# Mixed transformer layers: gated FFN, convolution branch, memory attention, normalised projections

A Trainium2 kernel in raw Bass, and a series of changes to it. Each change is traced through the code, then its result is given.

The kernel runs layers over 256 token rows of width 1024, with fp32 products built from high and low float32r parts that `lin_A` and `lin_B` multiply on the tensor engine. Weights stream on the sync queue into a ring of raw slots, are split into `whi` and `wlo`, and are consumed in the order of `plan` through `next_slot`. Eight PSUM banks hold the sums; the scalar and vector engines evacuate them, and GpSimd does small SBUF work. `P.op` gives each counted instruction a semaphore increment and returns a token, and `P.wait` makes an engine wait for a token. The list `free[b]` holds the tokens of the last readers of bank `b`, which `take(b)` makes the tensor engine wait for before the bank is written again.

## The inputs

The reference program's inputs, by name, type and shape:

~~~text
x: float32 [1, 256, 1024]
mem: float32 [1, 256, 1024]
positions: int32 [1, 256]
ffn1_norm_g: float32 [2, 1024]
ffn1_w_gate: float32 [2, 1024, 2816]
ffn1_w_up: float32 [2, 1024, 2816]
ffn1_w_down: float32 [2, 2816, 1024]
mix_norm_g: float32 [2, 1024]
mem_norm_g: float32 [2, 1024]
w_mem_kv: float32 [2, 1024, 512]
mem_q_norm_g: float32 [2, 64]
mem_k_norm_g: float32 [2, 64]
w_o: float32 [2, 1024, 1024]
ffn2_norm_g: float32 [2, 1024]
ffn2_w_gate: float32 [2, 1024, 2816]
ffn2_w_up: float32 [2, 1024, 2816]
ffn2_w_down: float32 [2, 2816, 1024]
a_w_in: float32 [1, 1024, 1792]
a_dw_kernel: float32 [1, 31, 1, 768]
a_dw_bias: float32 [1, 768]
a_ln_g: float32 [1, 768]
a_ln_b: float32 [1, 768]
kv_norm_g: float32 [1024]
w_kv: float32 [1024, 1536]
k_norm_g: float32 [64]
b_w_in: float32 [1, 1024, 1024]
b_q_norm_g: float32 [1, 64]
norm_pre_2: float32 [1, 1024]
norm_post_2: float32 [1, 1024]
w_in_2: float32 [1, 1024, 6664]
b_if_2: float32 [1, 8]
conv_qk_2: float32 [1, 4, 1024]
lambda_qk_2: float32 [1, 4, 64]
norm_a_2: float32 [1, 512]
norm_b_2: float32 [1, 512]
w_a_2: float32 [1, 512, 1024]
w_b_2: float32 [1, 512, 1024]
w_out_2: float32 [1, 1024, 1024]
~~~

## The kernel

This version passes the check below. Parts that the changes do not touch are left out, as marked.

~~~python
from contextlib import ExitStack
import concourse.bass as bass
import numpy as np
from concourse import mybir
F32 = mybir.dt.float32
F32R = mybir.dt.float32r
BF16 = mybir.dt.bfloat16
I32 = mybir.dt.int32
ALU = mybir.AluOpType
ACT = mybir.ActivationFunctionType
AX = mybir.AxisListType.X
D = 1024
S = 256
FF = 2816
NEG = -1.0e30
EPS = 1e-6
NDG = 16
CONV_PE = (1, 3, 5)
CONV_DVE = (0, 2, 4)
SLOT = 1024
RAW, SPLIT, AHEAD = 7, 5, 4
def wide(ap, axis, n):
    v = ap.unsqueeze(axis)
    shape = list(v.shape)
    shape[axis] = n
    return v.broadcast_to(shape)
def rows128(row):
    return row.partition_broadcast(128)
class Program:
    def __init__(self, nc, ctx):
        self.nc, self.ctx = nc, ctx
        self.engines = {"pe": nc.tensor, "act": nc.scalar, "dve": nc.vector, "pool": nc.gpsimd, "sp": nc.sync}
        self.sems, self.counts = {}, {}
        self.seen = {e: {} for e in self.engines}
    def sem(self, name):
        if name not in self.sems:
            self.sems[name] = self.ctx.enter_context(self.nc.semaphore(name))
            self.counts[name] = 0
        return self.sems[name]
    def op(self, eng, fn, *waits, sem=None, by=1):
        self.wait(eng, *waits)
        name = f"{eng}_{sem}" if sem else f"{eng}_done"
        s = self.sem(name)
        self.counts[name] += by
        fn().then_inc(s, by)
        return (name, self.counts[name])
    def quiet(self, eng, fn, *waits):
        self.wait(eng, *waits)
        fn()
    def wait(self, eng, *waits):
        for w in waits:
            if w is None:
                continue
            name, n = w
            if self.seen[eng].get(name, 0) >= n:
                continue
            self.seen[eng][name] = n
            s = self.sems[name]
            self.engines[eng].wait_ge(s, n)
def program(nc, A, out, dbg=None):
    with ExitStack() as ctx:
        build(nc, ctx, A, out, dbg or {})
def build(nc, ctx, A, out, dbg):
    P = Program(nc, ctx)
    pe, act, dve, pool = nc.tensor, nc.scalar, nc.vector, nc.gpsimd
    def sb(name, shape, dt=F32, c=ctx):
        return c.enter_context(nc.sbuf_tensor(name, shape, dt))
    psum = ctx.enter_context(nc.psum_tensor("psum", [128, 8, 512], F32))
    bank = [psum[:, i, :] for i in range(8)]
    free = [[] for _ in range(8)]
    def V(fn, *w, sem=None):
        return P.op("dve", fn, *w, sem=sem)
    def C(fn, *w, sem=None):
        return P.op("act", fn, *w, sem=sem)
    def G(fn, *w, sem=None):
        return P.op("pool", fn, *w, sem=sem)
    def T(fn, *w, sem=None):
        return P.op("pe", fn, *w, sem=sem)
    def MM(o, l, r, start, stop, *w):
        P.quiet("pe", lambda: pe.matmul(o, l, r, start=start, stop=stop, skip_group_check=True), *w)
    def MMi(o, l, r, start, stop, *w):
        return T(lambda: pe.matmul(o, l, r, start=start, stop=stop, skip_group_check=True), *w)
    def take(b):
        P.wait("pe", *free[b])
        free[b] = []
# ... lines 86 to 110 left out
    def slots_A(w, K, c0, n=256):
        for k in range(0, K, 4):
            plan.append((w, k, min(4, K - k), c0, n))
    def slots_B(w, K, c0, n):
        kk = SLOT // n
        for k in range(0, K, kk):
            plan.append((w, k, kk, c0, n))
# ... lines 118 to 120 left out
    def at_slot(ahead, f):
        hooks.setdefault(state["used"] + ahead, []).append(f)
    def view(t, j, nk, n):
        return t[:, j, 0:nk * n].rearrange("p (k n) -> p k n", k=nk)
    loaded = []
    def load_weights(i):
        while state["dma"] <= min(i, len(plan) - 1):
            j = state["dma"]
            w, k0, nk, c0, n = plan[j]
            if j >= RAW:
                P.wait("sp", lo_done[j - RAW])
            src = w[k0 * 128:(k0 + nk) * 128, c0:c0 + n].rearrange("(k p) n -> p k n", p=128)
            dst = view(raw, j % RAW, nk, n)
            loaded.append(P.op("sp", lambda: nc.sync.dma_start(dst, src), sem=f"w{j % RAW}", by=16))
            state["dma"] += 1
# ... lines 136 to 150 left out
    class Slot:
        pass
    def next_slot(key):
        i = state["used"]
        for f in hooks.pop(i, []):
            f()
        assert plan[i][1:] == key, (plan[i], key)
        split_to(i + AHEAD)
        s = Slot()
        s.hi = view(whi, i % SPLIT, key[1], key[3])
        s.lo = view(wlo, i % SPLIT, key[1], key[3])
        s.th, s.tl = hi_done[i], lo_done[i]
        state["used"] += 1
        return s
    def lin_A(x, w, K, c0, b):
        return run(lin_A_steps(x, w, K, c0, b))
    def lin_A_steps(x, w, K, c0, b):
        take(b)
        for k0 in range(0, K, 4):
            m = min(4, K - k0)
            s = next_slot((k0, m, c0, 256))
            for k in range(m):
                kc = k0 + k
                for j in range(2):
                    o = bank[b][:, j * 256:(j + 1) * 256]
                    hi = s.hi[:, k, j * 128:(j + 1) * 128]
                    lo = s.lo[:, k, j * 128:(j + 1) * 128]
                    last = kc == K - 1 and j == 1
                    MM(o, hi, x[0][:, kc, :], kc == 0 and j == 0, False, s.th, x[2][kc][0])
                    MM(o, hi, x[1][:, kc, :], False, False, x[2][kc][1])
                    P.wait("pe", s.tl)
                    if k == m - 1 and j == 1:
                        t = T(lambda: pe.matmul(o, lo, x[0][:, kc, :], start=False, stop=last,
                                                skip_group_check=True), sem="w")
                    else:
                        MM(o, lo, x[0][:, kc, :], False, last)
            pe_done.append(t)
            yield t
    tail_done = [[None, None], [None, None]]
    def lin_B(x, w, K, c0, n, banks, tail=0):
        kk = SLOT // n if n >= 64 else K
        for tt in range(2):
            for b in banks[tt]:
                take(b)
        for k0 in range(0, K - tail, kk):
            s = next_slot((k0, kk, c0, n))
            P.wait("pe", s.th)
            for k in range(kk):
                kc = k0 + k
                P.wait("pe", x[2][kc][0], x[2][kc][1])
                for tt in range(2):
                    jobs = []
                    for xi, wi in ((0, 0), (1, 0), (0, 1)):
                        for j, b in enumerate(banks[tt]):
                            jobs.append((xi, wi, j, b))
                    for i, (xi, wi, j, b) in enumerate(jobs):
                        w0, w1 = j * 512, min(n, (j + 1) * 512)
                        o = bank[b][:, 0:w1 - w0]
                        l = x[xi][:, kc, tt * 128:(tt + 1) * 128]
                        r = (s.lo if wi else s.hi)[:, k, w0:w1]
                        st = kc == 0 and xi == 0 and wi == 0
                        sp_ = kc == K - 1 and wi == 1
                        if wi:
                            P.wait("pe", s.tl)
                        if k == kk - 1 and tt == 1 and i == len(jobs) - 1:
                            t = T(lambda o=o, l=l, r=r, sp_=sp_: pe.matmul(
                                o, l, r, start=False, stop=sp_, skip_group_check=True), sem="w")
                        else:
                            MM(o, l, r, st, sp_)
            pe_done.append(t)
            yield t
        ss = [next_slot((k, 1, c0, n)) for k in range(K - tail, K)]
        for tt in range(2 if tail else 0):
            for j, b in enumerate(banks[tt]):
                w0, w1 = j * 512, (j + 1) * 512
                for k, s in zip(range(K - tail, K), ss):
                    l = [x[i][:, k, tt * 128:(tt + 1) * 128] for i in range(2)]
                    MM(bank[b][:], l[0], s.hi[:, 0, w0:w1], False, False, s.th, x[2][k][0])
                    MM(bank[b][:], l[1], s.hi[:, 0, w0:w1], False, False, x[2][k][1])
                    t = MMi(bank[b][:], l[0], s.lo[:, 0, w0:w1], False, k == K - 1, s.tl)
                tail_done[tt][j] = t
    def run(g):
        t = None
        for t in g:
            pass
        return t
    def load(dst, src, *w, slow=False, eng="sp"):
        n = state.setdefault("loads", 0)
        state["loads"] += 1
        q = nc.sync if eng == "sp" else nc.scalar
        return P.op(eng, lambda: q.dma_start(dst, src, allow_slow_non_contiguous=slow), *w, sem=f"l{n}", by=16)
    t = G(lambda: pool.memset(ident[:], 0.0))
    t_ident = G(lambda: pool.affine_select(out=ident[:], in_=ident[:], compare_op=ALU.not_equal, fill=1.0,
                                           base=0, pattern=[[-1, 128]], channel_multiplier=1), t)
    t = G(lambda: pool.memset(ones[:], 1.0))
    t_ones = t
    t_ln1 = G(lambda: pool.memset(ln1[:], 1.0 / 768))
    t_upper = G(lambda: pool.affine_select(out=upper[:], in_=ones[:], compare_op=ALU.is_ge, fill=0.0,
                                           base=0, pattern=[[1, 128]], channel_multiplier=-1), t)
    t_identb = G(lambda: pool.tensor_copy(identb[:], ident[:]), t_ident)
    t = G(lambda: pool.memset(maskb[:], 0.0))
    t_mask = G(lambda: pool.affine_select(out=maskb[:], in_=maskb[:], compare_op=ALU.is_ge, fill=NEG,
                                          base=0, pattern=[[-1, 128]], channel_multiplier=1), t)
    t_half = G(lambda: pool.memset(mhalf[:], -0.5))
    t = None
    for tt in range(2):
        ti = G(lambda tt=tt: pool.iota(kTm[0][:, 0, :], pattern=[[1, S]], base=-128 * tt, channel_multiplier=-1,
                                       allow_small_or_imprecise_dtypes=True), t)
        for h in range(4):
            c = 8.0 * 2.0 ** (-2 * (h + 1))
            t = G(lambda tt=tt, h=h, c=c: pool.tensor_scalar(alib[:, tt, h, :], kTm[0][:, 0, :], c, None, ALU.mult), ti)
    t_alib = G(lambda: pool.affine_select(out=alib[:, 0], in_=alib[:, 0], compare_op=ALU.is_ge, fill=NEG, base=0,
                                          pattern=[[0, 4], [-1, S]], channel_multiplier=1), t)
# ... lines 264 to 266 left out
    row_free = [None, None]
    def rstd_of(ss, rs, n, t, width=1):
        t = G(lambda: pool.tensor_scalar(rs, ss, 1.0 / n, EPS, ALU.mult, ALU.add), t)
        return G(lambda: pool.tensor_tensor(rs, rs, mhalf[:, 0:width], ALU.pow), t)
    class Norm:
        pass
# ... lines 273 to 290 left out
    def norm(b, ahead=(2, 3)):
        N = Norm()
# ... lines 293 to 314 left out
        def two():
            for tt in range(2):
                t = MMi(bank[b][:, 128 + tt * 128:256 + tt * 128], ones[:], diag[:, tt, :], True, True, N.td[tt])
            st_["dgfree"] = t
            N.t_row = C(lambda: act.copy(N.row, bank[b][:, 128:384]), t, row_free[N.i])
            free[b] = [N.t_row]
        at_slot(ahead[0], one)
        at_slot(ahead[1], two)
        return N
    def to_T(src_of, n_chunks, dst, d0, ready, banks, tt, skip=0):
        res = []
        for i, c in enumerate(range(0, n_chunks, 4)):
            m = min(4, n_chunks - c)
            b = banks[i % len(banks)]
            take(b)
            P.wait("pe", t_ident, *ready)
            for j in range(m):
                f = lambda b=b, j=j, c=c: pe.transpose(bank[b][:, j * 128:(j + 1) * 128], src_of(c + j), ident[:])
                if j == m - 1:
                    t = T(f)
                else:
                    P.quiet("pe", f)
            src = bank[b][:, 0:m * 128].rearrange("p (k n) -> p k n", k=m)
            oh = dst[0][:, d0 + c:d0 + c + m, tt * 128:(tt + 1) * 128]
            ol = dst[1][:, d0 + c:d0 + c + m, tt * 128:(tt + 1) * 128]
            th = C(lambda oh=oh, src=src: act.copy(oh, src), t)
            tl = V(lambda oh=oh, ol=ol, src=src: dve.tensor_tensor(ol, src, oh.bitcast(F32), ALU.subtract), th)
            free[b] = [th, tl]
            for k in range(m):
                dst[2][d0 + c + k] = [th, tl]
            res += [th, tl]
        last_T[0] = t
        return res
    last_T = [None]
    def from_rows(src, ready, g, tg, dst, banks, rs, xg, xfree):
        r = [None, None]
        for tt in range(2):
            c, t = rs[tt]
            r[tt] = V(lambda: dve.scalar_tensor_tensor(out=xg[:, tt, :], in0=src[:, tt, :], scalar=c, in1=g,
                                                       op0=ALU.mult, op1=ALU.mult), t, tg, ready, xfree)
        P.wait("act", xfree)
        for tt in range(2):
            to_T(lambda c: xg[:, tt, c * 128:(c + 1) * 128], 8, dst, 0, [r[tt]], banks[tt], tt)
        return last_T[0]
    def row_stats(src, ready, junk, jfree, c0):
        r = []
        for tt in range(2):
            s = small[:, c0 + 2 * tt:c0 + 2 * tt + 1]
            o = small[:, c0 + 2 * tt + 1:c0 + 2 * tt + 2]
            t = C(lambda: act.activation(junk[:, tt, :], src[:, tt, :], ACT.Square, accum_out=s), ready, jfree)
            r.append((o, rstd_of(s, o, D, t)))
        return r
    def add_h(p, b, t, scale, N, targets, tmp, tmpfree):
# ... lines 368 to 371 left out
        else:
            o = tmp.rearrange("p (a b) -> p a b", a=2)
            src = bank[b][:].rearrange("p (a b) -> p a b", a=2)
            t = V(lambda: dve.scalar_tensor_tensor(out=o, in0=src, scalar=scale, in1=wide(N.row, 1, 2),
                                                   op0=ALU.mult, op1=ALU.mult), t, N.t_row)
            free[b] = [t]
            row_free[N.i] = t
            t = V(lambda: dve.tensor_tensor(pair, tmp, pair, ALU.add), t, h_done[p])
        h_done[p] = t
        prep(p, targets)
    def ffn(wg, wu, wd, x, N, gT, targets):
# ... lines 383 to 385 left out
        for p in range(FF // 256):
            bg, bu = (0, 1) if p % 2 == 0 else (2, 3)
            t1 = lin_A(x, wg, 8, p * 256, bg)
            t2 = lin_A(x, wu, 8, p * 256, bu)
            r, s, q = gr[:, p % 2, :], gr[:, p % 2, :], pr[:, p % 2, :]
            tr = V(lambda: dve.tensor_tensor(r.rearrange("p (a b) -> p a b", a=2),
                                             bank[bg][:].rearrange("p (a b) -> p a b", a=2), wide(N.row, 1, 2),
                                             ALU.mult), t1, N.t_row, *sgf[p % 2])
            free[bg] = [tr]
            ts = C(lambda: act.activation(s, r, ACT.Silu), tr, *sgf[p % 2])
            tm = V(lambda: dve.tensor_tensor(q, s, bank[bu][:], ALU.mult), ts, t2, *sgf[p % 2])
            free[bu] = [tm]
            oh = gh[:, 2 * p:2 * p + 2, :].rearrange("p a b -> p (a b)")
            ol = gl[:, 2 * p:2 * p + 2, :].rearrange("p a b -> p (a b)")
            th = C(lambda: act.copy(oh, q), tm)
            tl = V(lambda: dve.tensor_tensor(ol, q, oh.bitcast(F32), ALU.subtract), th)
            sgf[p % 2] = [ts, th, tl]
            gt_[2 * p] = gt_[2 * p + 1] = [th, tl]
        x_last = pe_done[-1]
        targets = [(gi, xx, x_last if f is None else f) for gi, xx, f in targets]
        for p in range(4):
            t = lin_A((gh, gl, gt_), wd, 22, p * 256, 4 + p)
            add_h(p, 4 + p, t, 0.5, N, targets, sqb_tmp(p), None)
        return x_last
    def sqb_tmp(p):
        return htmp[:, p % 2, :]
    def head_rms(src, nh, c0, g, tg, dst, ready, sq, mid=lambda: None):
        ss = small[:, c0:c0 + nh]
        rs = small[:, c0 + 16:c0 + 16 + nh]
        v = src.rearrange("p (h d) -> p h d", d=64)
        o = dst.rearrange("p (h d) -> p h d", d=64)
        q = sq.rearrange("p (h d) -> p h d", d=64)
        t = V(lambda: dve.tensor_tensor(q, v, v, ALU.mult), *ready)
        t = V(lambda: dve.reduce_sum(ss, q, AX), t)
        t = rstd_of(ss, rs, 64, t, nh)
        mid()
        t = V(lambda: dve.tensor_tensor(o, v, wide(rs, 2, 64), ALU.mult), t)
        return V(lambda: dve.tensor_tensor(o, o, wide(g, 1, nh), ALU.mult), t, tg)
    def padded_T(src_of, n, dst, c0, tt, ready, b):
        take(b)
        P.wait("pe", t_ident, *ready)
        for j in range(n):
            t = T(lambda: pe.transpose(bank[b][:, j * 128:(j + 1) * 128], src_of(j), ident[:]))
        for e in range(2):
            q = slice(64 * e, 64 * e + 64)
            src = bank[b][q, 0:n * 128].rearrange("p (k n) -> p k n", k=n)
            o = dst[q, 2 * c0 + e:2 * (c0 + n):2, tt * 128:(tt + 1) * 128]
            t = C(lambda: act.copy(o, src), t)
        free[b] = [t]
        return t
    def plain_T(src_of, n, dst_of, ready, b, eng="act"):
        take(b)
        P.wait("pe", t_ident, *ready)
        for j in range(n):
            f = lambda j=j: pe.transpose(bank[b][:, j * 128:(j + 1) * 128], src_of(j), ident[:])
            if j == n - 1:
                t = T(f)
            else:
                P.quiet("pe", f)
        src = bank[b][:, 0:n * 128].rearrange("p (k n) -> p k n", k=n)
        if eng == "act":
            t = C(lambda: act.copy(dst_of, src), t)
        else:
            t = V(lambda: dve.tensor_copy(dst_of, src), t)
        free[b] = [t]
        return t
    def attend(jobs, pbuf, ptbuf, att, sbase, banks, vbank):
        n = len(jobs)
        st = [dict() for _ in jobs]
        pf, ptf = [None] * 3, [None] * 2
        done = []
        def scores(i):
            tt, causal, heads, oc, ready = jobs[i]
            kw = 128 * (tt + 1) if causal else 256
            b = banks[i % 2]
            take(b)
            take(b + 1)
            P.wait("pe", *ready)
            ps = psum[:, b:b + 2, 0:kw]
            for h, (qT, kT, vv) in enumerate(heads):
# ... lines 466 to 536 left out
    def dump(name, ap, *w):
        if name in dbg:
            t = load(dbg[name], ap, *w)
            dumps.append(t)
            for e in ("dve", "act", "pe", "pool"):
                P.wait(e, t)
    dumps = []
    DA = {k: A[k] for k in A}
    def plan_ffn(which, l):
        for p in range(FF // 256):
            slots_A(DA[which + "_w_gate"][l], 8, p * 256)
            slots_A(DA[which + "_w_up"][l], 8, p * 256)
        for p in range(4):
            slots_A(DA[which + "_w_down"][l], 22, p * 256)
# ... lines 551 to 584 left out
    LOWB = [[0, 1], [2, 3]]
# ... lines 586 to 612 left out
    for p in range(4):
# ... lines 614 to 621 left out
        h_done[p] = t
        prep(p, [(0, X0, None)])
        if p == 0:
            split_to(0)
    N = norm(5)
# ... lines 627 to 631 left out
    def run_ffn(which, l, x, N, targets):
        c = ExitStack()
        gh = sb(f"gh{which}{l}", [128, 22, S], F32R, c)
        gl = sb(f"gl{which}{l}", [128, 22, S], F32R, c)
        gr = sb(f"gr{which}{l}", [128, 2, 512], F32, c)
        pr = sb(f"pr{which}{l}", [128, 2, 512], F32, c)
        r = ffn(DA[which + "_w_gate"][l], DA[which + "_w_up"][l], DA[which + "_w_down"][l], x, N,
                (gh, gl, gr, pr), targets)
        c.close()
        return r
    rsm = []
    def mem_stats():
        rsm.extend(row_stats(mem, t_mem, xg0, None, 24))
    def mem_first():
        t = from_rows(mem, t_mem, gn[:], t_gn0, X1, [[4, 5], [6, 7]], rsm, xg0, None)
        rsm.append(load(gn[:], rows128(A["mem_norm_g"][1]), t))
    at_slot(12, mem_stats)
    at_slot(16, mem_first)
    x0_last = run_ffn("ffn1", 0, X0, N, [(1, X0, None)])
    N = norm(4)
    dump("h1", hT[:], *h_done)
    mx = ExitStack()
    hc = sb("hc", [128, 6, 30 + S], F32, mx)
    cv = sb("cv", [128, 6, S], F32, mx)
    rows = sb("rows", [34, 768], F32, mx)
    taps = sb("taps", [128, 6, 34], F32, mx)
    sg = sb("sgm", [128, 2, 512], F32, mx)
    gr = sb("grm", [128, 2, 512], F32, mx)
    qm = sb("qm", [128, 2, 256], F32, mx)
    sq = sb("sqm", [128, 2, 256], F32, mx)
    qTm = sb("qTm", [128, 4, S], F32, mx)
    att = sb("attm", [128, 2, 256], F32, mx)
    scr = sb("scrm", [128, 5, 512], F32, mx)
    pbuf, ptbuf = scr[:, 0:3, :], scr[:, 3:5, :]
    xg = scr[:, 0:4, :].rearrange("p (t a) b -> p t (a b)", t=2)
    dgs = sb("dgs", [128, NDG, 128], F32, mx)
    ffn_last = pe_done[-1]
    for e in ("act", "dve", "pool"):
        P.wait(e, ffn_last)
    tr_ = [load(rows[0:31, :], A["a_dw_kernel"][0].rearrange("k a c -> k (a c)"), eng="act"),
           load(rows[31:32, :], A["a_dw_bias"], eng="act"), load(rows[32:33, :], A["a_ln_g"], eng="act"),
           load(rows[33:34, :], A["a_ln_b"], eng="act")]
    tz = G(lambda: pool.memset(hc[:, :, 0:30], 0.0))
    tzq = G(lambda: pool.memset(qTm[:], 0.0))
    def load_taps():
        take(7)
        P.wait("pe", t_ident, *tr_)
        for c in range(6):
            t = T(lambda: pe.transpose(bank[7][:, c * 34:(c + 1) * 34], rows[:, c * 128:(c + 1) * 128],
                                       ident[0:34, 0:34]))
        st_["taps"] = V(lambda: dve.tensor_copy(taps[:].rearrange("p a b -> p (a b)"), bank[7][:, 0:204]), t)
        free[7] = [st_["taps"]]
    at_slot(3, load_taps)
    hcs = []
    dgt = []
    def diags(upto):
        while len(dgt) < min(upto, 31 * len(CONV_PE)):
            i = len(dgt)
            c, k = CONV_PE[i // 31], i % 31
            w = dgfree[i - NDG] if i >= NDG else None
            if i % 3 == 2:
                dgt.append(G(lambda: pool.tensor_scalar(dgs[:, i % NDG, :], ident[:], taps[:, c, k:k + 1], None,
                                                        ALU.mult), st_["taps"], w))
            else:
                dgt.append(C(lambda: act.activation(dgs[:, i % NDG, :], ident[:], ACT.Copy, scale=taps[:, c, k:k + 1]),
                             st_["taps"], w))
    dgfree = []
    def conv_dve(cs):
        for c2 in range(0, len(cs), 2):
# ... lines 701 to 715 left out
    def conv_pe(cs, b):
        for c in cs:
            take(b)
            P.wait("pe", hcs[c // 2], tz)
            for k in range(31):
# ... lines 721 to 724 left out
                if k % 4 == 3:
                    yield
            tcv[c] = C(lambda: act.activation(cv[:, c, :], bank[b][:, 0:S], ACT.Identity, bias=taps[:, c, 31:32]), t)
            free[b] = [tcv[c]]
            yield
    def some(gen, n):
        for _ in range(n):
            next(gen, None)
    tcv = [None] * 6
    cd = conv_dve(CONV_DVE)
    sgf = [None, None]
    for p in range(3):
        ba, bg = (0, 1) if p % 2 == 0 else (2, 3)
        t1 = lin_A(X0, ain, 8, p * 256, ba)
        t2 = lin_A(X0, ain, 8, 768 + p * 256, bg)
        if p == 0:
            P.wait("pool", st_["taps"])
        r = gr[:, p % 2, :].rearrange("p (a b) -> p a b", a=2)
        s_ = sg[:, p % 2, :].rearrange("p (a b) -> p a b", a=2)
        b3 = lambda b: bank[b][:].rearrange("p (a b) -> p a b", a=2)
        tr = V(lambda: dve.tensor_tensor(r, b3(bg), wide(N.row, 1, 2), ALU.mult), t2, N.t_row, sgf[p % 2])
        free[bg] = [tr]
        ts = C(lambda: act.activation(s_, r, ACT.Sigmoid), tr, sgf[p % 2])
        ta = V(lambda: dve.tensor_tensor(r, b3(ba), wide(N.row, 1, 2), ALU.mult), ts, t1)
        free[ba] = [ta]
        row_free[N.i] = ta
        tm = V(lambda: dve.tensor_tensor(hc[:, 2 * p:2 * p + 2, 30:30 + S], s_, r, ALU.mult), ta, tz)
        sgf[p % 2] = tm
        hcs.append(tm)
        if p:
            some(cd, 10)
    diags(NDG)
    cp = conv_pe(CONV_PE, 7)
    tq = run(lin_B(X0, ain, 8, 1536, 256, [[5], [6]]))
    x0_last = tq
    tqs = []
    for tt in range(2):
        t = C(lambda: act.activation(qm[:, tt, :], bank[5 + tt][:, 0:256], ACT.Copy, scale=N.col[tt]), tq, N.t_col)
        free[5 + tt] = [t]
        tqs.append(t)
    some(cd, 8)
    tmk, tmv = [[], []], [[], []]
    def mem_kv(l, x, bk, each, mid, between):
        for t in lin_B(x, DA["w_mem_kv"][l], 8, 0, 512, bk):
            each()
        for tt in range(2):
            b = bk[tt][0]
            t2 = C(lambda: act.copy(mkv[l][:, tt, :], bank[b][:]), t)
            free[b] = [t2]
            tmv[l].append(t2)
            tmk[l].append(head_rms(mkv[l][:, tt, 0:256], 4, 32 + 64 * tt, hg[:, 2 + l, :], thg[2 + l],
                                   mkv[l][:, tt, 0:256], [t2], sq[:, tt, :], mid))
        between()
        tmk[l] = [plain_T(lambda j: mkv[l][:, tt, j * 128:(j + 1) * 128], 2,
                          kTm[l][:, :, tt * 128:(tt + 1) * 128], [t3], bk[tt][0]) for tt, t3 in enumerate(tmk[l])]
    tqn = []
    def q_heads():
        for tt in range(2):
            yield
            tqn.append(head_rms(qm[:, tt, :], 4, 32 + 64 * tt, hg[:, 0, :], thg[0], qm[:, tt, :], [tqs[tt]],
                                sq[:, tt, :], lambda: some(cd, 3)))
            some(cd, 1)
    qh = q_heads()
    def kv0_step():
        some(cd, 2)
        next(qh, None)
    mem_kv(0, X1, [[4], [5]], kv0_step, lambda: some(cd, 3), lambda: some(cp, 8))
    x1_last = pe_done[-1]
    P.wait("dve", x0_last)
    from_rows(mem, t_mem, gn[:], rsm[2], X0, LOWB, rsm, xg, None)
    some(cp, 8)
    def mem_jobs(l, qTp, ready, oc0):
        jobs = []
        for tt in range(2):
            for c in range(2):
                heads = []
                for h in range(2):
                    heads.append((lambda tt, c=c, h=h: qTp[:, 2 * c + h, tt * 128:(tt + 1) * 128],
                                  lambda kw, c=c: kTm[l][:, c, :],
                                  lambda k, c=c, h=h: mkv[l][:, k, 256 + (2 * c + h) * 64:256 + (2 * c + h + 1) * 64]))
                jobs.append((tt, False, heads, oc0 + c * 128, ready + tmk[l] + tmv[l]))
        return jobs
    tqT = []
    for tt in range(2):
        tqT.append(padded_T(lambda j: qm[:, tt, j * 128:(j + 1) * 128], 2, qTm, 0, tt, [tqn[tt], tzq], 6))
    for t in attend(mem_jobs(0, qTm, tqT, 0), pbuf, ptbuf, att, 160, [0, 2, 4, 6], 5):
        some(cd, 6)
        some(cp, 3)
    tatt = t
    some(cd, 500)
    some(cp, 500)
    XS = X1
    P.wait("act", x1_last)
    P.wait("dve", x1_last)
    for tt in range(2):
        to_T(lambda c: att[:, tt, c * 128:(c + 1) * 128], 2, XS, 6, [tatt], [tt], tt)
    take(2)
    take(3)
    for c in range(6):
        t = MMi(bank[2][:, 0:S], ln1[:], cv[:, c, :], c == 0, c == 5, t_ln1, tcv[c])
    gm = lin_B(X0, DA["w_mem_kv"][1], 8, 0, 512, [[4], [5]])
    next(gm)
    hcv = hc[:, :, 0:S]
    for c in range(6):
        u = V(lambda: dve.tensor_tensor(cv[:, c, :], cv[:, c, :], bank[2][:, 0:S], ALU.subtract), t, tcv[c])
        ts = C(lambda: act.activation(hcv[:, c, :], cv[:, c, :], ACT.Square), u)
        for tt in range(2):
            t2 = MMi(bank[3][:, 4 * tt:4 * tt + 4], hcv[:, c, tt * 128:(tt + 1) * 128], ones[:, 0:4],
                     c == 0 and tt == 0, c == 5, ts)
    free[2] = [u]
    next(gm)
    var, rst = small[:, 24:26], small[:, 26:28]
    t2 = V(lambda: dve.tensor_scalar(var, bank[3][:, 0:8:4], 1.0 / 768, EPS, ALU.mult, ALU.add), t2)
    t2 = G(lambda: pool.tensor_tensor(rst, var, mhalf[:, 0:2], ALU.pow), t2)
    td = [V(lambda: dve.tensor_scalar(diag[:, tt, :], ident[:], rst[:, tt:tt + 1], None, ALU.mult), t2,
            st_["dgfree"]) for tt in range(2)]
    for tt in range(2):
        t3 = MMi(bank[3][:, 128 + tt * 128:256 + tt * 128], ones[:], diag[:, tt, :], True, True, td[tt])
    st_["dgfree"] = t3
    for c in range(6):
        u3 = V(lambda: dve.tensor_tensor(cv[:, c, :], cv[:, c, :], bank[3][:, 128:384], ALU.mult), t3)
        t4 = C(lambda: act.activation(cv[:, c, :], cv[:, c, :], ACT.Silu, bias=taps[:, c, 33:34],
                                      scale=taps[:, c, 32:33]), u3)
        t5 = C(lambda: act.copy(XS[0][:, c, :], cv[:, c, :]), t4)
        t6 = V(lambda: dve.tensor_tensor(XS[1][:, c, :], cv[:, c, :], XS[0][:, c, :].bitcast(F32), ALU.subtract), t5)
        XS[2][c] = [t5, t6]
    free[3] = [u3]
    for tg_ in gm:
        pass
    x0_last = pe_done[-1]
    dump("prim", cv[:], t4)
    dump("mo", att[:], tatt)
    for p in range(4):
        t = lin_A(XS, DA["w_o"][0], 8, p * 256, p)
        if p == 0:
            for tt in range(2):
                t2 = C(lambda: act.copy(mkv[1][:, tt, :], bank[4 + tt][:]), tg_)
                free[4 + tt] = [t2]
                tmv[1].append(t2)
                t3 = head_rms(mkv[1][:, tt, 0:256], 4, 32 + 64 * tt, hg[:, 3, :], thg[3],
                              mkv[1][:, tt, 0:256], [t2], sq[:, tt, :])
                tmk[1].append((tt, t3))
        if p == 1:
            tmk[1] = [plain_T(lambda j: mkv[1][:, tt, j * 128:(j + 1) * 128], 2,
                              kTm[1][:, :, tt * 128:(tt + 1) * 128], [t3], 6) for tt, t3 in tmk[1]]
        add_h(p, p, t, 1.0, None, [(2, X0, x0_last)], None, None)
    x1_last = pe_done[-1]
    N = norm(4)
# ... lines 873 to 875 left out
    for e in ("dve", "act"):
        P.wait(e, x1_last, ("act_done", P.counts["act_done"]) if e == "dve" else ("dve_done", P.counts["dve_done"]),
               *dumps)
    x0_last = run_ffn("ffn2", 0, X0, N, [(3, X1, x1_last), (4, X0, None)])
    N = norm(4)
    dump("h3", hT[:], *h_done)
# ... lines 882 to 896 left out
    N = norm(7)
# ... lines 898 to 921 left out
    t_cs = C(lambda: act.activation(cs[:], ang[:], ACT.Sin), t)
    def rope(x, tt, nh, tmp, t):
        v = x.rearrange("p (h d) -> p h d", d=64)
        x1, x2 = v[:, :, 0:8], v[:, :, 8:16]
        co = wide(cs[:, tt, 0, :], 1, nh)
        si = wide(cs[:, tt, 1, :], 1, nh)
        m = [tmp[:, i, :].rearrange("p (h d) -> p h d", d=8) for i in range(4)]
        for o, a, b in ((m[0], x1, co), (m[1], x2, si), (m[2], x2, co), (m[3], x1, si)):
            u = V(lambda: dve.tensor_tensor(o, a, b, ALU.mult), t, t_cs)
        V(lambda: dve.tensor_tensor(x1, m[0], m[1], ALU.subtract), u)
        return V(lambda: dve.tensor_tensor(x2, m[2], m[3], ALU.add), u)
# ... lines 933 to 944 left out
    tzq = G(lambda: pool.memset(qT[:], 0.0))
    def out_rows(dst, b, n, c, t, tc, eng):
        if eng == "act":
            u = C(lambda: act.activation(dst, bank[b][:, 0:n], ACT.Copy, scale=c), t, tc)
        else:
            u = V(lambda: dve.tensor_scalar(dst, bank[b][:, 0:n], c, None, ALU.mult), t, tc)
        free[b] = [u]
        return u
    BQ = [[0, 1], [2, 3]]
    BV = [[4, 5], [6, 0]]
    KB = [[4, 5], [6, 0]]
# ... lines 956 to 958 left out
    BQ = [[1, 2], [3, 4]]
# ... lines 960 to 972 left out
    BV = [[5, 6], [7, 0]]
# ... lines 974 to 1026 left out
    N = norm(6)
# ... lines 1028 to 1033 left out
    N = norm(4)
# ... lines 1035 to 1066 left out
    def load_ctap():
        take(5)
        P.wait("pe", t_crow)
        for c in range(8):
            t = T(lambda: pe.transpose(bank[5][:, c * 4:(c + 1) * 4], crow[:, c * 128:(c + 1) * 128], ident[0:4, 0:4]))
        st_["ctap"] = V(lambda: dve.tensor_copy(ctap[:].rearrange("p a b -> p (a b)"), bank[5][:, 0:32]), t)
        free[5] = [st_["ctap"]]
        st_["pf0"] = t
# ... lines 1075 to 1090 left out
    def scaled(o, b, t, q=slice(0, 128)):
        return V(lambda: dve.tensor_tensor(o, bank[b][q, :].rearrange("p (a n) -> p a n", a=2),
                                           wide(N.row[q], 1, 2), ALU.mult), t, N.t_row)
# ... lines 1094 to 1113 left out
    s = next_slot((0, 8, 4608, 8))
    P.wait("pe", s.th, s.tl)
    for tt in range(2):
        b = 5 + tt
# ... lines 1118 to 1129 left out
    for c in range(4):
        b = c
        t = lin_A(X0, win, 8, c * 256, b)
        if c < 2:
            for e in range(2):
                q = slice(64 * e, 64 * e + 64)
                u = scaled(aq[q, 4 * c + e:4 * c + e + 3:2, :], b, t, q)
                P.wait("dve", tzq)
        else:
            u = scaled(ak[:, 2 * c - 4:2 * c - 2, :], b, t)
# ... lines 1140 to 1157 left out
    u = V(lambda: dve.tensor_scalar(lf, fg, 0.0, None, ALU.min), t_gt)
    t_lf = V(lambda: dve.tensor_tensor(lf, lf, e2, ALU.subtract), t, u)
    gv = lin_B(X0, win, 8, 3072, 512, [[5], [6]])
    next(gv)
    take(4)
    MM(bank[4][:, 0:4], upper[:], gates[:, 0, 8:12], True, True, t_lf, t_upper)
    MM(bank[4][:, 4:8], ones[:], gates[:, 0, 8:12], True, False)
    t = MMi(bank[4][:, 4:8], upper[:], gates[:, 1, 8:12], False, True)
    t = V(lambda: dve.tensor_copy(Fc, bank[4][:, 0:8].rearrange("p (a b) -> p a b", a=2)), t)
    free[4] = [t]
    t_w = V(lambda: dve.tensor_tensor(w_, gt[:, :, 0:4], Fc, ALU.subtract), t)
    dump("F", gates[:], t_w)
    for t in gv:
# ... lines 1171 to 1174 left out
    t_vb = u
    t = run(lin_B(X0, win, 8, 1024, 512, [[4], [7]]))
    for tt, b in enumerate((4, 7)):
        u = V(lambda: dve.tensor_scalar(va[:, tt, :], bank[b][:], N.col[tt], None, ALU.mult), t, N.t_col)
        free[b] = [u]
    t_va = u
    tzo = []
    tgab = []
    def rest():
        for i, c0 in enumerate((1536, 3584, 4096)):
            for t in lin_B(X0, win, 8, c0, 512, [[6], [7]]):
                yield
            for tt in range(2):
                u = V(lambda: dve.tensor_scalar(zob[:, i, tt, :], bank[6 + tt][:], N.col[tt], None, ALU.mult), t)
                free[6 + tt] = [u]
            tzo.append(u)
        for c in range(8):
            b = 6 + c % 2
            for t in lin_A_steps(X0, win, 8, 4616 + c * 256, b):
                yield
            g_ = ga_t if c < 4 else gb_t
            u = scaled(g_[:, 2 * (c % 4):2 * (c % 4) + 2, :], b, t)
            free[b] = [u]
            tgab.append(u)
    rg = rest()
    st = [dict() for _ in range(8)]
    pf, ptf = [st_["pf0"]] * 3, [None] * 2
    toa = []
    def d_scores(i):
        tt, h = i // 4, i % 4
        kw = 128 * (tt + 1)
        b = 2 * (i % 2)
        take(b)
        take(b + 1)
        P.wait("pe", t_alib, t_identb, *taT)
        ps = psum[:, b:b + 2, 0:kw]
        for c in range(2):
            MM(ps[:, c, :], aq[:, 2 * h + c, tt * 128:(tt + 1) * 128], ak[:, h, 0:kw], True, False)
            t = MMi(ps[:, c, :], identb[:], alib[:, tt, h, 0:kw], False, True)
        col0 = 160 + 12 * (i % 3)
        mx_, nb, sm, rc = (small[:, col0 + 2 * q:col0 + 2 * q + 2] for q in range(4))
        t = V(lambda: dve.reduce_max(mx_, ps, AX), t, st[i - 3]["fin"] if i >= 3 else None)
        t = V(lambda: dve.tensor_scalar(nb, mx_, -0.125, None, ALU.mult), t)
# ... lines 1218 to 1221 left out
        free[b] = free[b + 1] = [te]
        t = V(lambda: dve.reciprocal(rc, sm), te)
        t = V(lambda: dve.tensor_scalar(rc[:, 1:2], rc[:, 1:2], lam[:, 5:6], None, ALU.mult), t, t_lamn)
        t = V(lambda: dve.tensor_scalar(p[:, 1, :], p[:, 1, :], rc[:, 1:2], None, ALU.mult), t)
        t = V(lambda: dve.scalar_tensor_tensor(out=p[:, 0, :], in0=p[:, 0, :], scalar=rc[:, 0:1], in1=p[:, 1, :],
                                               op0=ALU.mult, op1=ALU.add), t)
        st[i].update(p=p[:, 0, :], tp=t, kw=kw)
    def pv_turn(st, i):
        s = st[i]
        nk = s["kw"] // 128
        take(4)
        P.wait("pe", s["tp"])
        for k in range(nk):
            t = T(lambda: pe.transpose(bank[4][:, k * 128:(k + 1) * 128], s["p"][:, k * 128:(k + 1) * 128], ident[:]))
        pf[i % 3] = t
        s["pt"] = C(lambda: act.copy(ptbuf[:, i % 2, 0:nk * 128], bank[4][:, 0:nk * 128]), t, ptf[i % 2])
        free[4] = [s["pt"]]
    def pv_values(st, i, v, tv, b):
        h = i % 4
        s = st[i]
        nk = s["kw"] // 128
        take(b)
        P.wait("pe", s["pt"], tv)
        for k in range(nk):
            t = T(lambda: pe.matmul(bank[b][:, 0:128], ptbuf[:, i % 2, k * 128:(k + 1) * 128],
                                    v[:, k, h * 128:(h + 1) * 128], start=k == 0, stop=k == nk - 1,
                                    skip_group_check=True))
        ptf[i % 2] = t
        return t
# ... lines 1251 to 1323 left out
    tsa = C(lambda: act.activation(f1(0), f1(0), ACT.Silu), tzo[0])
    def head128(x, z, ng, tng, mul, ready, tz_, c0, scratch, res):
        v = x.rearrange("p (g d) -> p g d", d=128)
        q = scratch.rearrange("p (g d) -> p g d", d=128)
# ... lines 1328 to 1342 left out
    def ya_steps():
        yield from head128(flat(oa[:]), f1(0), nab[:, 0, :], t_na, 1.0 - lam_init, toa, tsa, 200,
                           flat(aq)[:, 0:1024], toaf)
        dump("ya", oa[:], toaf[0])
        P.wait("act", x1_last)
        P.wait("dve", x1_last)
        for tt in range(2):
            yield
            to_T(lambda c: oa[:, tt, c * 128:(c + 1) * 128], 4, X1, 0, [toaf[0]], [3], tt)
# ... lines 1352 to 1381 left out
    YA = (xh[1], xl[1], X1[2])
# ... lines 1383 to 1390 left out
    YB = (xh[1][:, 4:8, :], xl[1][:, 4:8, :], X1[2][4:8])
# ... lines 1392 to 1431 left out
_INS = ['x', 'mem', 'positions', 'ffn1_norm_g', 'ffn1_w_gate', 'ffn1_w_up', 'ffn1_w_down', 'mix_norm_g',
# ... lines 1433 to 1436 left out
def kernel(**inputs):
# ... lines 1438 to 1443 left out
    for name in _INS:
        a = _np.ascontiguousarray(inputs[name])
        arrays[f"in_{name}"] = a
        args[name] = nc.dram_tensor(f"in_{name}", a.shape, _mybir.dt.from_np(a.dtype), kind="ExternalInput").ap()
    out = nc.dram_tensor("out_0", (1, S, D), _mybir.dt.float32, kind="ExternalOutput").ap()
# ... lines 1449 to 1452 left out
~~~

## The check

Each version is built for the chip and then run in the instruction-level simulator with its race detector on. The run must end, and the outputs must be finite and agree with the reference within bounds. A version can fail by a data race (a PSUM bank conflict among them), a semaphore race, a deadlock, NaN or inf, wrong values, a read of memory that it has not written, or a refusal by the build. The simulator fills memory that was never written with NaN and refuses most reads of bytes that still belong to an earlier tile.

## Change 1, to the kernel above

~~~diff
--- before.py
+++ after.py
@@ -418,7 +418,6 @@
         t = V(lambda: dve.tensor_tensor(q, v, v, ALU.mult), *ready)
         t = V(lambda: dve.reduce_sum(ss, q, AX), t)
         t = rstd_of(ss, rs, 64, t, nh)
-        mid()
         t = V(lambda: dve.tensor_tensor(o, v, wide(rs, 2, 64), ALU.mult), t)
         return V(lambda: dve.tensor_tensor(o, o, wide(g, 1, nh), ALU.mult), t, tg)
     def padded_T(src_of, n, dst, c0, tt, ready, b):
@@ -661,6 +660,7 @@
     sq = sb("sqm", [128, 2, 256], F32, mx)
     qTm = sb("qTm", [128, 4, S], F32, mx)
     att = sb("attm", [128, 2, 256], F32, mx)
+    stat = sg[:].rearrange("p a (b c) -> p (a b) c", b=2)
     scr = sb("scrm", [128, 5, 512], F32, mx)
     pbuf, ptbuf = scr[:, 0:3, :], scr[:, 3:5, :]
     xg = scr[:, 0:4, :].rearrange("p (t a) b -> p t (a b)", t=2)
@@ -764,7 +764,7 @@
         tqs.append(t)
     some(cd, 8)
     tmk, tmv = [[], []], [[], []]
-    def mem_kv(l, x, bk, each, mid, between):
+    def mem_kv(l, x, bk, each):
         for t in lin_B(x, DA["w_mem_kv"][l], 8, 0, 512, bk):
             each()
         for tt in range(2):
@@ -772,24 +772,14 @@
             t2 = C(lambda: act.copy(mkv[l][:, tt, :], bank[b][:]), t)
             free[b] = [t2]
             tmv[l].append(t2)
-            tmk[l].append(head_rms(mkv[l][:, tt, 0:256], 4, 32 + 64 * tt, hg[:, 2 + l, :], thg[2 + l],
-                                   mkv[l][:, tt, 0:256], [t2], sq[:, tt, :], mid))
-        between()
-        tmk[l] = [plain_T(lambda j: mkv[l][:, tt, j * 128:(j + 1) * 128], 2,
-                          kTm[l][:, :, tt * 128:(tt + 1) * 128], [t3], bk[tt][0]) for tt, t3 in enumerate(tmk[l])]
-    tqn = []
-    def q_heads():
-        for tt in range(2):
-            yield
-            tqn.append(head_rms(qm[:, tt, :], 4, 32 + 64 * tt, hg[:, 0, :], thg[0], qm[:, tt, :], [tqs[tt]],
-                                sq[:, tt, :], lambda: some(cd, 3)))
-            some(cd, 1)
-    qh = q_heads()
-    def kv0_step():
-        some(cd, 2)
-        next(qh, None)
-    mem_kv(0, X1, [[4], [5]], kv0_step, lambda: some(cd, 3), lambda: some(cp, 8))
+            t3 = head_rms(mkv[l][:, tt, 0:256], 4, 32 + 64 * tt, hg[:, 2 + l, :], thg[2 + l],
+                          mkv[l][:, tt, 0:256], [t2], sq[:, tt, :])
+            tmk[l].append(plain_T(lambda j: mkv[l][:, tt, j * 128:(j + 1) * 128], 2,
+                                  kTm[l][:, :, tt * 128:(tt + 1) * 128], [t3], bk[tt][0]))
+    mem_kv(0, X1, [[4], [5]], lambda: some(cd, 4))
     x1_last = pe_done[-1]
+    some(cp, 8)
+    some(cd, 10)
     P.wait("dve", x0_last)
     from_rows(mem, t_mem, gn[:], rsm[2], X0, LOWB, rsm, xg, None)
     some(cp, 8)
@@ -806,7 +796,9 @@
         return jobs
     tqT = []
     for tt in range(2):
-        tqT.append(padded_T(lambda j: qm[:, tt, j * 128:(j + 1) * 128], 2, qTm, 0, tt, [tqn[tt], tzq], 6))
+        t = head_rms(qm[:, tt, :], 4, 32 + 64 * tt, hg[:, 0, :], thg[0], qm[:, tt, :], [tqs[tt]], sq[:, tt, :])
+        tqT.append(padded_T(lambda j: qm[:, tt, j * 128:(j + 1) * 128], 2, qTm, 0, tt, [t, tzq], 6))
+        some(cd, 10)
     for t in attend(mem_jobs(0, qTm, tqT, 0), pbuf, ptbuf, att, 160, [0, 2, 4, 6], 5):
         some(cd, 6)
         some(cp, 3)
@@ -819,36 +811,34 @@
     for tt in range(2):
         to_T(lambda c: att[:, tt, c * 128:(c + 1) * 128], 2, XS, 6, [tatt], [tt], tt)
     take(2)
-    take(3)
     for c in range(6):
         t = MMi(bank[2][:, 0:S], ln1[:], cv[:, c, :], c == 0, c == 5, t_ln1, tcv[c])
     gm = lin_B(X0, DA["w_mem_kv"][1], 8, 0, 512, [[4], [5]])
     next(gm)
+    tm = C(lambda: act.copy(stat[:, 0, :], bank[2][:, 0:S]), t)
+    free[2] = [tm]
+    t = V(lambda: dve.tensor_tensor(cv[:], cv[:], wide(stat[:, 0, :], 1, 6), ALU.subtract), tm, *tcv)
     hcv = hc[:, :, 0:S]
+    ts = C(lambda: act.activation(hcv, cv[:], ACT.Square), t)
+    take(3)
     for c in range(6):
-        u = V(lambda: dve.tensor_tensor(cv[:, c, :], cv[:, c, :], bank[2][:, 0:S], ALU.subtract), t, tcv[c])
-        ts = C(lambda: act.activation(hcv[:, c, :], cv[:, c, :], ACT.Square), u)
-        for tt in range(2):
-            t2 = MMi(bank[3][:, 4 * tt:4 * tt + 4], hcv[:, c, tt * 128:(tt + 1) * 128], ones[:, 0:4],
-                     c == 0 and tt == 0, c == 5, ts)
-    free[2] = [u]
+        t2 = MMi(bank[3][:, 0:S], ln1[:], hcv[:, c, :], c == 0, c == 5, ts)
     next(gm)
-    var, rst = small[:, 24:26], small[:, 26:28]
-    t2 = V(lambda: dve.tensor_scalar(var, bank[3][:, 0:8:4], 1.0 / 768, EPS, ALU.mult, ALU.add), t2)
-    t2 = G(lambda: pool.tensor_tensor(rst, var, mhalf[:, 0:2], ALU.pow), t2)
-    td = [V(lambda: dve.tensor_scalar(diag[:, tt, :], ident[:], rst[:, tt:tt + 1], None, ALU.mult), t2,
-            st_["dgfree"]) for tt in range(2)]
-    for tt in range(2):
-        t3 = MMi(bank[3][:, 128 + tt * 128:256 + tt * 128], ones[:], diag[:, tt, :], True, True, td[tt])
-    st_["dgfree"] = t3
+    t2 = V(lambda: dve.tensor_scalar(stat[:, 1, :], bank[3][:, 0:S], EPS, None, ALU.add), t2)
+    free[3] = [t2]
+    t3 = C(lambda: act.activation(stat[:, 2, :], stat[:, 1, :], ACT.Sqrt), t2)
+    t3 = V(lambda: dve.reciprocal(stat[:, 3, :], stat[:, 2, :]), t3)
+    t3 = V(lambda: dve.tensor_tensor(stat[:, 2, :], stat[:, 3, :], stat[:, 3, :], ALU.mult), t3)
+    t3 = V(lambda: dve.tensor_tensor(stat[:, 2, :], stat[:, 2, :], stat[:, 1, :], ALU.mult), t3)
+    t3 = V(lambda: dve.tensor_scalar(stat[:, 2, :], stat[:, 2, :], -0.5, 1.5, ALU.mult, ALU.add), t3)
+    t3 = V(lambda: dve.tensor_tensor(stat[:, 3, :], stat[:, 3, :], stat[:, 2, :], ALU.mult), t3)
     for c in range(6):
-        u3 = V(lambda: dve.tensor_tensor(cv[:, c, :], cv[:, c, :], bank[3][:, 128:384], ALU.mult), t3)
+        u3 = V(lambda: dve.tensor_tensor(cv[:, c, :], cv[:, c, :], stat[:, 3, :], ALU.mult), t3)
         t4 = C(lambda: act.activation(cv[:, c, :], cv[:, c, :], ACT.Silu, bias=taps[:, c, 33:34],
                                       scale=taps[:, c, 32:33]), u3)
         t5 = C(lambda: act.copy(XS[0][:, c, :], cv[:, c, :]), t4)
         t6 = V(lambda: dve.tensor_tensor(XS[1][:, c, :], cv[:, c, :], XS[0][:, c, :].bitcast(F32), ALU.subtract), t5)
         XS[2][c] = [t5, t6]
-    free[3] = [u3]
     for tg_ in gm:
         pass
     x0_last = pe_done[-1]
~~~

The change computes the convolution branch's normalisation statistics in `stat`, a view of `sg`, with a square root and one refinement step, and runs the `head_rms` calls without interleaved `mid` steps. Two things are to be checked: whether every reader of `sg` has finished before `stat` is written over it, and whether `take(2)`, the moved `take(3)` and the new `free` entries order all uses of banks 2 and 3.

The last readers of `sg` are the vector multiplies `tm` of the gated loop, which read `s_` and are kept in `hcs`. `conv_pe` makes the tensor engine wait on `hcs[c // 2]` for channels 1, 3 and 5, hence on all three entries. The mean matmuls wait on every `tcv[c]`, and the first write of `stat`, `act.copy(stat[:, 0, :], bank[2][:, 0:S])`, waits on their token `t`. Each later write of `stat` waits on a token that descends from that copy, so no read of `sg` is outstanding.

`take(2)` precedes the first mean matmul, and bank 2 then has one reader, the new `tm`, recorded in `free[2]`. Between the old and new places of `take(3)`, the tensor engine writes bank 2 and, through `gm`, banks 4 and 5, and no line there changes `free[3]`. The moved call therefore consumes the same entries ahead of the six matmuls into bank 3. Their one reader, `t2`, is recorded in `free[3]`. The `w_o` calls of `lin_A` for `p` equal to 2 and 3 wait on both records. `qm` is still normalised once per `tt`, by the call whose token `padded_T` waits on, and `plain_T` takes bank 4 or 5 behind the copy recorded in `free[b]`.

Verdict: it passes the check.

Result: the version passed the check.

## Change 2, to the kernel above

~~~diff
--- before.py
+++ after.py
@@ -819,7 +819,6 @@
     for tt in range(2):
         to_T(lambda c: att[:, tt, c * 128:(c + 1) * 128], 2, XS, 6, [tatt], [tt], tt)
     take(2)
-    take(3)
     for c in range(6):
         t = MMi(bank[2][:, 0:S], ln1[:], cv[:, c, :], c == 0, c == 5, t_ln1, tcv[c])
     gm = lin_B(X0, DA["w_mem_kv"][1], 8, 0, 512, [[4], [5]])
~~~

The change removes the `take(3)` that preceded the mean matmuls into bank 2, so the variance matmuls write bank 3 without consuming `free[3]`. Two things are to be checked: whether the wait on `ts` already places those matmuls after every earlier reader of bank 3, and whether the entries left in `free[3]` are needed by no one before `free[3] = [u3]` replaces them.

Bank 3 was last used by `tr` of the gated loop at `p` 1, by `th` and `tl` of `to_T` under `LOWB`, and by the `attend` jobs whose `psum[:, b:b + 2, 0:kw]` has `b` equal to 2. The Trainium skill, page "PSUM — Partial Sum Buffer", allows only ScalarE and VectorE to read PSUM and calls their queues strict FIFO. All those reads are issued before the loop with `u` and `ts`. Every variance matmul waits on `ts`, which stands behind the earlier scalar instructions; `ts` waits on `u`, which stands behind the earlier vector ones. Both counts rise by one per counted instruction, so the earlier readers have finished when bank 3 is written.

From the removed line to `free[3] = [u3]`, the `take` calls are those of `gm` for banks 4 and 5. The two `t3` matmuls into bank 3 wait on `td`, which descends from the vector read of the variance. The leftover entries name reads already covered by `ts`, so replacing them loses nothing. The next `take(3)`, in `lin_A` with `p` 3, waits on `u3`.

Verdict: it passes the check.

Result: the version passed the check.

## Change 3, to the kernel above

~~~diff
--- before.py
+++ after.py
@@ -848,7 +848,6 @@
         t5 = C(lambda: act.copy(XS[0][:, c, :], cv[:, c, :]), t4)
         t6 = V(lambda: dve.tensor_tensor(XS[1][:, c, :], cv[:, c, :], XS[0][:, c, :].bitcast(F32), ALU.subtract), t5)
         XS[2][c] = [t5, t6]
-    free[3] = [u3]
     for tg_ in gm:
         pass
     x0_last = pe_done[-1]
~~~

The change removes `free[3] = [u3]`, the record that the last vector multiply reading bank 3 must finish before the bank is taken again. Two things are to be checked: whether the waits on `XS[2]` place the `lin_A` call that writes bank 3 after `u3`, and whether no other tensor-engine write reaches bank 3 before those waits.

The earlier `take(3)` left `free[3]` empty, so the `take(3)` inside `lin_A` for `p` 3 now waits on nothing. In the normalisation loop `t4` waits on `u3`, `t5` on `t4`, and `t6` on `t5`; `XS[2][c]` receives `[t5, t6]`. `lin_A` waits on `x[2][kc][0]` and `x[2][kc][1]` for each `kc`, and `x` is `XS`. The first of these calls, for `p` 0, therefore waits at `kc` 5 on the `t6` of channel 5. That token is a `dve_done` count higher than the counts of all six `u3` multiplies. The matmuls for `p` 3 stand later in the same stream, and the Trainium skill, page "TensorE: Matmul & The Clock Gate", states that matmuls start and complete in program order.

After the two `t3` matmuls, the tensor engine gets the remainder of `gm`, which writes banks 4 and 5, and then `lin_A` for `p` 0, which writes bank 0. Anything issued after that call is behind its waits, including `plain_T` on bank 6 and the calls for banks 1, 2 and 3. No write of bank 3 can meet a running `u3`.

Verdict: it passes the check.

Result: the version passed the check.
